# RMS-norm row statistics moved from ScalarE to VectorE, a prescaled averaging matrix, and a regrouped final scale and store

A Trainium2 kernel in Tile, reviewed for correctness before it was run.

## The reference

~~~python
import math
import jax, jax.numpy as jnp
from jax import lax
import numpy as np
D_MODEL = 2048
BATCH = 1
SEQ = 256
DEPTH = 1
CHUNK = 64
EPS = 1e-6
S5_GROUPS = 32
S5_GROUP_DIM = 16
S5_WIDTH = S5_GROUPS * S5_GROUP_DIM
S5_STATE = 64
S5_DT_MIN = 1e-3
S5_DT_MAX = 1e-1
HG_HEADS = 6
HG_DK = 128
HG_DV = 128
HG_KEY_WIDTH = HG_HEADS * HG_DK
HG_WIDTH = HG_HEADS * HG_DV
ML_HEADS = 4
ML_DH = 192
ML_WIDTH = ML_HEADS * ML_DH
ML_CONV = 4
MIX_WIDTH = S5_WIDTH + HG_WIDTH + ML_WIDTH
N_BRANCH = 3
FFN_DIM = 5632
FFN_CONV = 3
IN_WIDTHS = (S5_WIDTH,
             HG_KEY_WIDTH, HG_KEY_WIDTH,
             HG_WIDTH, HG_WIDTH,
             ML_WIDTH, ML_WIDTH, ML_WIDTH,
             ML_HEADS, ML_HEADS,
             N_BRANCH * D_MODEL)
IN_TOTAL = 12040
kernel_name = "hybrid_s5_hgrn2_mlstm_convffn"
def _split_points():
    pts, acc = [], 0
    for w in IN_WIDTHS[:-1]:
        acc += w
        pts.append(acc)
    return pts
def rms_norm(x, g):
    xf = x.astype(jnp.float32)
    y = xf * lax.rsqrt(jnp.mean(xf * xf, axis=-1, keepdims=True) + EPS)
    return (y * g.astype(jnp.float32)).astype(x.dtype)
def causal_dwconv(x, w, b):
    k, c = w.shape[0], x.shape[-1]
    y = lax.conv_general_dilated(x, w[:, None, :].astype(x.dtype), window_strides=(1,),
                                 padding=((k - 1, 0),), dimension_numbers=('NWC', 'WIO', 'NWC'),
                                 feature_group_count=c)
    return y + b.astype(x.dtype)
def to_chunks(t, n_heads, d):
    bsz, seq = t.shape[0], t.shape[1]
    return t.reshape(bsz, seq // CHUNK, CHUNK, n_heads, d).transpose(1, 0, 3, 2, 4)
def from_chunks(t):
    nc, bsz, h, l, d = t.shape
    return t.transpose(1, 0, 3, 2, 4).reshape(bsz, nc * l, h, d)
def s5_mixer(u, lam_re, lam_im, log_dt, b_re, b_im, c_re, c_im, d_skip, w_glu, b_glu):
    bsz, seq, _ = u.shape
    f32 = jnp.float32
    uf = u.astype(f32).reshape(bsz, seq, S5_GROUPS, S5_GROUP_DIM)
    dt = jnp.exp(log_dt.astype(f32))[:, None]
    lr, li = lam_re.astype(f32), lam_im.astype(f32)
    mag = jnp.exp(lr * dt)
    ar, ai = mag * jnp.cos(li * dt), mag * jnp.sin(li * dt)
    den = lr * lr + li * li
    cr = ((ar - 1.0) * lr + ai * li) / den
    ci = (ai * lr - (ar - 1.0) * li) / den
    br_, bi_ = b_re.astype(f32), b_im.astype(f32)
    bbr = cr[..., None] * br_ - ci[..., None] * bi_
    bbi = cr[..., None] * bi_ + ci[..., None] * br_
    xr = jnp.einsum('bsgp,gnp->bsgn', uf, bbr)
    xi = jnp.einsum('bsgp,gnp->bsgn', uf, bbi)
    ar_f = jnp.broadcast_to(ar, xr.shape)
    ai_f = jnp.broadcast_to(ai, xr.shape)
    def combine(e1, e2):
        a1r, a1i, x1r, x1i = e1
        a2r, a2i, x2r, x2i = e2
        return (a2r * a1r - a2i * a1i, a2r * a1i + a2i * a1r,
                a2r * x1r - a2i * x1i + x2r, a2r * x1i + a2i * x1r + x2i)
    _, _, sr, si = lax.associative_scan(combine, (ar_f, ai_f, xr, xi), axis=1)
    y = (jnp.einsum('bsgn,gpn->bsgp', sr, c_re.astype(f32))
         - jnp.einsum('bsgn,gpn->bsgp', si, c_im.astype(f32))
         + d_skip.astype(f32).reshape(S5_GROUPS, S5_GROUP_DIM) * uf)
    y = jax.nn.gelu(y.reshape(bsz, seq, S5_WIDTH))
    y = y * jax.nn.sigmoid(y @ w_glu.astype(f32) + b_glu.astype(f32))
    return y.astype(u.dtype)
def hgrn2_mixer(q_in, f_in, i_in, g_in, lb, norm_g):
    bsz, seq, _ = q_in.shape
    f32 = jnp.float32
    q = jax.nn.silu(q_in.astype(f32))
    lbf = lb.astype(f32)
    f = lbf + (1.0 - lbf) * jax.nn.sigmoid(f_in.astype(f32))
    logf = jnp.log(f)
    k = 1.0 - f
    v = i_in.astype(f32)
    qc, kc = to_chunks(q, HG_HEADS, HG_DK), to_chunks(k, HG_HEADS, HG_DK)
    vc, gc = to_chunks(v, HG_HEADS, HG_DV), to_chunks(logf, HG_HEADS, HG_DK)
    causal = jnp.tril(jnp.ones((CHUNK, CHUNK), dtype=bool))
    def step(state, xs):
        qb, kb, vb, gb = xs
        cum = jnp.cumsum(gb, axis=2)
        last = cum[:, :, -1:, :]
        inter = jnp.einsum('bhtk,bhkv->bhtv', qb * jnp.exp(cum), state)
        diff = cum[:, :, :, None, :] - cum[:, :, None, :, :]
        decay = jnp.exp(jnp.where(causal[:, :, None], diff, -jnp.inf))
        scores = jnp.einsum('bhtk,bhsk,bhtsk->bhts', qb, kb, decay)
        out = inter + jnp.einsum('bhts,bhsv->bhtv', scores, vb)
        new_state = (jnp.exp(last[:, :, 0, :])[..., None] * state
                     + jnp.einsum('bhsk,bhsv->bhkv', kb * jnp.exp(last - cum), vb))
        return new_state, out
    s0 = jnp.zeros((bsz, HG_HEADS, HG_DK, HG_DV), f32)
    _, o = lax.scan(step, s0, (qc, kc, vc, gc))
    o = rms_norm(from_chunks(o), norm_g.reshape(HG_HEADS, HG_DV))
    o = o.reshape(bsz, seq, HG_WIDTH) * jax.nn.silu(g_in.astype(f32))
    return o.astype(q_in.dtype)
def mlstm_mixer(cx, v_in, o_in, ig_in, fg_in, conv_w, conv_b, w_qk, b_ig, b_fg, norm_g):
    bsz, seq, _ = cx.shape
    f32 = jnp.float32
    ca = jax.nn.silu(causal_dwconv(cx, conv_w, conv_b)).reshape(bsz, seq, ML_HEADS, ML_DH)
    qk = jnp.einsum('bshd,hde->bshe', ca, w_qk.astype(ca.dtype)).astype(f32)
    q = qk[..., :ML_DH].reshape(bsz, seq, ML_WIDTH)
    k = (qk[..., ML_DH:] * (ML_DH ** -0.5)).reshape(bsz, seq, ML_WIDTH)
    v = v_in.astype(f32)
    ig = (ig_in + b_ig).astype(f32)
    lf = jax.nn.log_sigmoid((fg_in + b_fg).astype(f32))
    qc, kc, vc = to_chunks(q, ML_HEADS, ML_DH), to_chunks(k, ML_HEADS, ML_DH), to_chunks(v, ML_HEADS, ML_DH)
    nch = seq // CHUNK
    icc = ig.reshape(bsz, nch, CHUNK, ML_HEADS).transpose(1, 0, 3, 2)
    fcc = lf.reshape(bsz, nch, CHUNK, ML_HEADS).transpose(1, 0, 3, 2)
    causal = jnp.tril(jnp.ones((CHUNK, CHUNK), dtype=bool))
    def step(carry, xs):
        cmat, nvec, m = carry
        qb, kb, vb, ib, fb = xs
        bcum = jnp.cumsum(fb, axis=-1)
        dmat = jnp.where(causal, bcum[..., :, None] - bcum[..., None, :] + ib[..., None, :], -jnp.inf)
        inter_log = bcum + m[..., None]
        m_t = jnp.maximum(inter_log, jnp.max(dmat, axis=-1))
        w_inter = jnp.exp(inter_log - m_t)
        w_intra = jnp.exp(dmat - m_t[..., None]) * jnp.einsum('bhtd,bhsd->bhts', qb, kb)
        num = (w_inter[..., None] * jnp.einsum('bhtk,bhkv->bhtv', qb, cmat)
               + jnp.einsum('bhts,bhsv->bhtv', w_intra, vb))
        den = w_inter * jnp.einsum('bhtk,bhk->bht', qb, nvec) + jnp.sum(w_intra, axis=-1)
        h = num / jnp.maximum(jnp.abs(den), jnp.exp(-m_t))[..., None]
        m_new = m_t[..., -1]
        decay = jnp.exp(bcum[..., -1] + m - m_new)
        ws = jnp.exp(bcum[..., -1:] - bcum + ib - m_new[..., None])
        c_new = decay[..., None, None] * cmat + jnp.einsum('bhs,bhsk,bhsv->bhkv', ws, kb, vb)
        n_new = decay[..., None] * nvec + jnp.einsum('bhs,bhsk->bhk', ws, kb)
        return (c_new, n_new, m_new), h
    init = (jnp.zeros((bsz, ML_HEADS, ML_DH, ML_DH), f32),
            jnp.zeros((bsz, ML_HEADS, ML_DH), f32),
            jnp.zeros((bsz, ML_HEADS), f32))
    _, h = lax.scan(step, init, (qc, kc, vc, icc, fcc))
    h = rms_norm(from_chunks(h), norm_g.reshape(ML_HEADS, ML_DH))
    h = h.reshape(bsz, seq, ML_WIDTH) * jax.nn.sigmoid(o_in.astype(f32))
    return h.astype(cx.dtype)
def conv_ffn(h, w_up, conv_w, conv_b, w_down):
    up = causal_dwconv(h @ w_up, conv_w, conv_b)
    a, b = up[..., :FFN_DIM], up[..., FFN_DIM:]
    return (jax.nn.silu(a) * b) @ w_down
def setup_inputs(seed: int = 0) -> dict:
    key = jax.random.key(seed)
    ks = jax.random.split(key, 32)
    f32 = jnp.float32
    L, G, N, P = DEPTH, S5_GROUPS, S5_STATE, S5_GROUP_DIM
    def nrm(k, shape, scale):
        return scale * jax.random.normal(k, shape, f32)
    n_idx = jnp.arange(N, dtype=f32)
    return {
        'x': nrm(ks[0], (BATCH, SEQ, D_MODEL), 1.0),
        'mix_norm': 1.0 + nrm(ks[1], (L, D_MODEL), 0.02),
        'w_in': nrm(ks[2], (L, D_MODEL, IN_TOTAL), D_MODEL ** -0.5),
        's5_lam_re': -0.5 + nrm(ks[3], (L, G, N), 0.01),
        's5_lam_im': math.pi * n_idx + nrm(ks[4], (L, G, N), 0.01),
        's5_log_dt': jax.random.uniform(ks[5], (L, G), f32, math.log(S5_DT_MIN), math.log(S5_DT_MAX)),
        's5_b_re': nrm(ks[6], (L, G, N, P), (2 * P) ** -0.5),
        's5_b_im': nrm(ks[7], (L, G, N, P), (2 * P) ** -0.5),
        's5_c_re': nrm(ks[8], (L, G, P, N), N ** -0.5),
        's5_c_im': nrm(ks[9], (L, G, P, N), N ** -0.5),
        's5_d': nrm(ks[10], (L, S5_WIDTH), 1.0),
        's5_w_glu': nrm(ks[11], (L, S5_WIDTH, S5_WIDTH), S5_WIDTH ** -0.5),
        's5_b_glu': nrm(ks[12], (L, S5_WIDTH), 0.02),
        'hg_lower_bounds': nrm(ks[13], (L, HG_KEY_WIDTH), 1.0),
        'hg_norm': 1.0 + nrm(ks[14], (L, HG_WIDTH), 0.02),
        'ml_conv_w': nrm(ks[15], (L, ML_CONV, ML_WIDTH), 0.5),
        'ml_conv_b': nrm(ks[16], (L, ML_WIDTH), 0.02),
        'ml_w_qk': nrm(ks[17], (L, ML_HEADS, ML_DH, 2 * ML_DH), ML_DH ** -0.5),
        'ml_b_ig': nrm(ks[18], (L, ML_HEADS), 0.1),
        'ml_b_fg': jnp.linspace(3.0, 6.0, ML_HEADS, dtype=f32)[None, :] + nrm(ks[19], (L, ML_HEADS), 0.01),
        'ml_norm': 1.0 + nrm(ks[20], (L, ML_WIDTH), 0.02),
        'w_branch': nrm(ks[21], (L, MIX_WIDTH, D_MODEL), (MIX_WIDTH / N_BRANCH) ** -0.5),
        'w_out': nrm(ks[22], (L, D_MODEL, D_MODEL), D_MODEL ** -0.5),
        'ffn_norm': 1.0 + nrm(ks[23], (L, D_MODEL), 0.02),
        'ffn_w_up': nrm(ks[24], (L, D_MODEL, 2 * FFN_DIM), D_MODEL ** -0.5),
        'ffn_conv_w': nrm(ks[25], (L, FFN_CONV, 2 * FFN_DIM), FFN_CONV ** -0.5),
        'ffn_conv_b': nrm(ks[26], (L, 2 * FFN_DIM), 0.02),
        'ffn_w_down': nrm(ks[27], (L, FFN_DIM, D_MODEL), FFN_DIM ** -0.5),
        'final_norm': 1.0 + nrm(ks[28], (D_MODEL,), 0.02),
    }
def reference(x, mix_norm, w_in, s5_lam_re, s5_lam_im, s5_log_dt, s5_b_re, s5_b_im, s5_c_re, s5_c_im,
              s5_d, s5_w_glu, s5_b_glu, hg_lower_bounds, hg_norm, ml_conv_w, ml_conv_b, ml_w_qk,
              ml_b_ig, ml_b_fg, ml_norm, w_branch, w_out, ffn_norm, ffn_w_up, ffn_conv_w, ffn_conv_b,
              ffn_w_down, final_norm):
    lbs = jax.nn.softmax(hg_lower_bounds.astype(jnp.float32), axis=0)
    lbs = jnp.cumsum(lbs, axis=0) - lbs[0:1]
    splits = _split_points()
    r_a, r_b = S5_WIDTH, S5_WIDTH + HG_WIDTH
    for l in range(DEPTH):
        h = rms_norm(x, mix_norm[l])
        (u_a, q_b, f_b, i_b, og_b, cx_c, v_c, o_c, ig_c, fg_c, gates) = jnp.split(h @ w_in[l], splits, axis=-1)
        y_a = s5_mixer(u_a, s5_lam_re[l], s5_lam_im[l], s5_log_dt[l], s5_b_re[l], s5_b_im[l],
                       s5_c_re[l], s5_c_im[l], s5_d[l], s5_w_glu[l], s5_b_glu[l])
        y_b = hgrn2_mixer(q_b, f_b, i_b, og_b, lbs[l], hg_norm[l])
        y_c = mlstm_mixer(cx_c, v_c, o_c, ig_c, fg_c, ml_conv_w[l], ml_conv_b[l], ml_w_qk[l],
                          ml_b_ig[l], ml_b_fg[l], ml_norm[l])
        wb = w_branch[l]
        g_a, g_b, g_c = (gates[..., :D_MODEL], gates[..., D_MODEL:2 * D_MODEL], gates[..., 2 * D_MODEL:])
        merged = (jax.nn.sigmoid(g_a) * (y_a @ wb[:r_a])
                  + jax.nn.sigmoid(g_b) * (y_b @ wb[r_a:r_b])
                  + jax.nn.sigmoid(g_c) * (y_c @ wb[r_b:]))
        x = x + merged @ w_out[l]
        x = x + conv_ffn(rms_norm(x, ffn_norm[l]), ffn_w_up[l], ffn_conv_w[l], ffn_conv_b[l], ffn_w_down[l])
    return rms_norm(x, final_norm)
_first_inputs = setup_inputs
def setup_inputs(seed=0):
    import zlib
    import numpy as np
    out = dict(_first_inputs(seed))
    spreads = {}
    factors = {'mix_norm': 3.129,
     's5_lam_re': 64.0,
     's5_lam_im': 30.752,
     's5_log_dt': 32.408,
     's5_b_re': 44.208,
     's5_b_im': 44.712,
     's5_c_re': 43.576,
     's5_c_im': 43.92,
     's5_b_glu': 64.0,
     'hg_norm': 8.0,
     'ml_conv_b': 3.147,
     'ml_b_ig': 64.0,
     'ml_norm': 64.0,
     'ffn_norm': 11.756,
     'ffn_conv_b': 11.839,
     'final_norm': 7.458}
    for name, (base, spread) in spreads.items():
        noise = np.random.default_rng([zlib.crc32(name.encode()), seed]).standard_normal(out[name].shape)
        drawn = base * np.exp(spread * noise) if base else spread * noise
        out[name] = __import__('jax').numpy.asarray(drawn.astype(out[name].dtype))
    for name, factor in factors.items():
        out[name] = (out[name] * factor).astype(out[name].dtype)
    return out
_narrow_inputs = setup_inputs
def setup_inputs(seed=0):
    out = dict(_narrow_inputs(seed))
    wider = {'s5_w_glu': 3.14, 's5_b_glu': 5.24, 'hg_norm': 5.31, 'final_norm': 3.08}
    for name, times in wider.items():
        mean = out[name].mean()
        out[name] = (mean + times * (out[name] - mean)).astype(out[name].dtype)
    return out
_drawn_inputs = setup_inputs
def setup_inputs(seed=0):
    import zlib
    import numpy as np
    out = dict(_drawn_inputs(seed))
    spreads = {}
    factors = {}
    for name, (base, spread) in spreads.items():
        noise = np.random.default_rng([zlib.crc32(name.encode()), seed]).standard_normal(out[name].shape)
        drawn = base * np.exp(spread * noise) if base else spread * noise
        out[name] = __import__('jax').numpy.asarray(drawn.astype(out[name].dtype))
    for name, factor in factors.items():
        out[name] = (out[name] * factor).astype(out[name].dtype)
    return out
~~~

## The kernel before

This version passed the check below.

Parts that the change does not touch are left out, as marked.

~~~python
import math
from contextlib import ExitStack
import numpy as np
import concourse.bass as bass
import concourse.tile as tile
from concourse import mybir
from concourse._compat import with_exitstack
F32 = mybir.dt.float32
F32R = mybir.dt.float32r
I32 = mybir.dt.int32
AF = mybir.ActivationFunctionType
ALU = mybir.AluOpType
MULT, ADD, SUB, MAX, MIN = ALU.mult, ALU.add, ALU.subtract, ALU.max, ALU.min
LN_EXP = "natural_log_exp_and_others"
TABLES = {AF.Ln: 1, AF.Exp: 1, AF.Sigmoid: 2, AF.Silu: 3, AF.Gelu_apprx_tanh: 4}
P = 128
T = 256
D = 2048
KT = D // P
NT = 2
EPS = 1e-6
S5W, HW, MW = 512, 768, 768
HEADS = 6
MH, MD = 4, 192
FF = 5632
FT = FF // P
RAW = 2112
COLS = {}
def _columns():
    at = 0
    for name, n in (("mix", KT), ("lre", 16), ("lim", 16), ("ldt", 16), ("ffn", KT), ("fin", KT),
                    ("s5d", 4), ("bglu", 4), ("lb", 6), ("hgn", 6), ("cw", 24), ("cb", 6), ("mln", 6),
                    ("fw", 3 * 2 * FT), ("fb", 2 * FT), ("gb", 2)):
        COLS[name] = (at, n)
        at += n
    return at
NCOL = _columns()
class Clock:
    def __init__(self):
        self.t = {"pe": 0.0, "act": 0.0, "dve": 0.0, "pool": 0.0}
        self.table = None
    def run(self, eng, after, cost):
        self.t[eng] = max(self.t[eng], after + 0.07) + cost
        return self.t[eng]
def width(ap):
    n = 1
# ... lines 47 to 50 left out
def hybrid_trunk(ctx: ExitStack, tc: tile.TileContext, a, dbg=None, stop=None):
    nc = tc.nc
    ctx.enter_context(tc.manual_schedule())
    pool = ctx.enter_context(tc.tile_pool(name="sb", bufs=1))
    psum = ctx.enter_context(tc.tile_pool(name="ps", bufs=1, space=bass.MemoryType.PSUM))
    ck = Clock()
    POWERS_AT, SCALED_AT = 34.0, 45.0
    ready = {}
    def sb(shape, dt, tag, bufs=1, name=None):
        return pool.tile(shape, dt, tag=tag, bufs=bufs, name=name or tag)
    def page(i, shape, dt=F32, name=None):
        return pool.tile(shape, dt, tag=f"pg{i}", bufs=1, name=name or f"pg{i}")
    def scratch(shape=(P, T), dt=F32, name="tk"):
        return pool.tile(list(shape), dt, tag="tk", bufs=8, name=name)
    def small(shape, name, dt=F32, bufs=1):
        return pool.tile(list(shape), dt, tag="sm_" + name, bufs=bufs, name=name)
    def main_ps():
        return psum.tile([P, 512], F32, tag="mp", bufs=4, name="mp")
    opened = []
    def ring():
        opened.append([psum.tile([P, 512], F32, tag="xp", bufs=4, name="xp"), False])
        return opened[-1][0]
    def side(n=1):
        while not all(opened[k - 4][1] for k in range(len(opened), len(opened) + n) if k >= 4):
            yield "wait"
        got = []
# ... lines 77 to 84 left out
    def act(out, in_, func, after=0.0, **kw):
# ... lines 86 to 88 left out
        ck.table = table or ck.table
        return ck.run("act", after, 0.18 + 0.00086 * width(in_) + 0.1 * len(kw) + load)
    def cost(eng, n, per):
        return (0.2 if n <= 64 else 0.15 + per * n) if eng == "dve" else 0.35 if n <= 64 else 0.3 + 2 * per * n
    def tt(out, in0, in1, op, after=0.0, eng="dve"):
        e = nc.vector if eng == "dve" else nc.gpsimd
        e.tensor_tensor(out=out, in0=in0, in1=in1, op=op)
        return ck.run(eng, after, cost(eng, width(out), 0.00104))
    def ts(out, in0, s1, op0, s2=None, op1=None, after=0.0, eng="dve"):
        e = nc.vector if eng == "dve" else nc.gpsimd
        if op1 is None:
            e.tensor_scalar(out=out, in0=in0, scalar1=s1, scalar2=None, op0=op0)
        else:
            e.tensor_scalar(out=out, in0=in0, scalar1=s1, scalar2=s2, op0=op0, op1=op1)
        return ck.run(eng, after, cost(eng, width(out), 0.0008))
    def stt(out, in0, s, in1, op0, op1, after=0.0):
        nc.vector.scalar_tensor_tensor(out=out, in0=in0, scalar=s, in1=in1, op0=op0, op1=op1)
        return ck.run("dve", after, cost("dve", width(out), 0.00104))
    def scan(out, d0, d1, init, op0, op1, after=0.0):
        nc.vector.tensor_tensor_scan(out=out, data0=d0, data1=d1, initial=init, op0=op0, op1=op1)
        return ck.run("dve", after, 0.13 + 0.00215 * width(out))
    def mm(out, lhsT, rhs, start, stop, after=0.0):
        nc.tensor.matmul(out, lhsT, rhs, start=start, stop=stop)
        n = width(rhs)
        t = ck.t["pe"]
        cost = 0.004 + 0.000445 * n if lhsT.dtype == F32R else max(0.224, 0.00168 * n)
        if after <= t:
            after = t - 0.07
        return ck.run("pe", after, cost)
    def transpose(out, in_, ident, after=0.0):
        nc.tensor.transpose(out, in_, ident)
        return ck.run("pe", max(after, ck.t["pe"]) - 0.07, 0.11)
    def f32(ap):
        return ap.bitcast(F32)
    def bc(ap, shape):
        return ap.broadcast_to(shape)
    def rsqrt_steps(v, shape, tag, bufs=1):
        r, w = small(shape, tag + "_r", bufs=bufs), small(shape, tag + "_w", bufs=bufs)
        nc.scalar.preload_act_table_set(LN_EXP)
        t = act(w, v, AF.Ln)
        t = act(r, w, AF.Exp, scale=-0.5, after=t)
        yield from until("dve", t)
        stt(w, r, -0.5, r, MULT, MULT)
        tt(w, w, v, MULT)
        return r, stt(r, w, 1.5, r, ADD, MULT)
    cols = sb([P, NCOL], F32, "cols")
    ident = sb([P, P], F32, "ident")
    ones = sb([P, P], F32, "ones")
    eps = sb([P, 1], F32, "eps")
    def col(name, i=0, n=1):
        at, _ = COLS[name]
        return cols[:, at + i:at + i + n]
    HX = sb([P, 2, KT, T], F32R, "HX")
    HH, HL = HX[:, 0], HX[:, 1]
    R1 = sb([P, T], F32, "R1")
    ACC = sb([P, T], F32, "ACC")
    r1c = sb([P, NT], F32, "r1c")
    def half(i, name):
        return pool.tile([P, 8, T], F32, tag=f"m8{i}", bufs=1, name=name)
    jobs = []
    def add_job(src, ncol, subs, need=None, before=None):
        jobs.append(dict(src=src, ncol=ncol, subs=subs, need=need, before=before))
        return jobs[-1]
    def load(job, part=None):
        if "raw" not in job:
            job["raw"] = sb([P, RAW], F32, "raw", bufs=3)
        for i, (c0, n) in enumerate(job.get("pieces") or [(0, job["ncol"])]):
            if part is None or i == part:
                nc.sync.dma_start(out=job["raw"][:, c0:c0 + n], in_=job["src"][:, c0:c0 + n])
    def split(job, c0, n):
        raw = job["raw"]
        wh = sb([P, RAW // 2], F32R, "wh", bufs=3)
        wl = sb([P, RAW // 2], F32R, "wl", bufs=3)
        t = act(wh[:, :n], raw[:, c0:c0 + n], AF.Copy)
        t = tt(wl[:, :n], raw[:, c0:c0 + n], f32(wh[:, :n]), SUB, after=t)
        return wh, wl, t
    gens = []
    margin = [0.0]
    rank = {"r1": 0, "s5": 1, "hg": 2, "ml": 3}
    def pump(upto=None):
        moved = True
        while moved:
            moved = False
            for g in list(gens):
                if upto is None and max(ck.t["dve"], ck.t["act"]) > ck.t["pe"] + LEAD:
                    return
                if upto is not None and rank[g[0]] > rank[upto]:
                    continue
                try:
                    if next(g[1]) != "wait":
                        moved = True
                        break
                except StopIteration:
                    gens.remove(g)
                    moved = True
                    break
    def drain(name, key=None):
        def open_yet():
            return key not in ready if key else any(g[0] == name for g in gens)
        margin[0] = 0.0
        while open_yet():
            before = dict(ck.t)
            pump(upto=name)
            if before == ck.t and open_yet():
                late = max(ck.t.values())
                if min(ck.t.values()) < late:
                    ck.t = dict.fromkeys(ck.t, late)
                else:
                    raise RuntimeError(f"{name} waits for what never comes")
        margin[0] = MARGIN
    def until(eng, t):
        while ck.t[eng] < t + (margin[0] if eng == "pe" else 0.0):
            yield "wait"
    def wait_for(*names):
        while not all(n in ready for n in names):
            yield "wait"
        return max(ready[n] for n in names)
    LOAD, SPLIT, LEAD, MARGIN = 3, 2, 2.25, 0.6
    FIRST = (6.0, 8.5, 9.6, 10.4, 13.0, 15.5, 18.5, 21.0, 24.0, 26.5, 28.5, 31.0)
    def run_jobs():
        subs = [(j, k) for j, job in enumerate(jobs) for k in range(len(job["subs"]))]
        loaded = [2]
        parts = {}
        late = []
        def load_to(j):
            while loaded[0] <= min(j, len(jobs) - 1):
                load(jobs[loaded[0]])
                loaded[0] += 1
        def split_to(i):
            while len(parts) <= min(i, len(subs) - 1):
                j, k = subs[len(parts)]
                job = jobs[j]
                load_to(j)
                c0, n, _ = job["subs"][k]
                parts[len(parts)] = split(job, c0, n)
        def step_all(its):
            left = []
# ... lines 226 to 234 left out
        split_to(SPLIT - 1)
        for i, (j, k) in enumerate(subs):
            job = jobs[j]
            if k == 0 and job["need"]:
                drain(*job["need"])
            if k == 0 and job["before"]:
                job["before"]()
            if job.get("flush") == k:
                while late:
                    late = step_all(late)
            for e in ("act", "dve"):
# ... lines 246 to 249 left out
            parts[i] = None
            ck.t["pe"] = max(ck.t["pe"], FIRST[i] if i < len(FIRST) else t)
            work = job["subs"][k][2](wh, wl)
            first, evac = True, None
            while evac is None:
                try:
                    next(work)
                except StopIteration as end:
                    evac = end.value or []
                if first:
                    late = step_all(late)
                    first = False
                pump()
            late += [f() for f in evac]
        while late:
            late = step_all(late)
    def form_a(src, moving, evac, nk=KT, need=None, before=None, flush=False, early=False, wide=False):
        st = {}
        def finish():
            yield from evac(st["ps"].rearrange("p (x t) -> p x t", x=2) if wide else st["ps"][:, :T])
            if early:
                shut(st["ps"])
        def sub(k0, n, first, last):
# ... lines 273 to 295 left out
            return fn
        at = 0
        for c0 in range(0, nk, 16):
            m = min(16, nk - c0)
            subs = []
            for s0 in range(0, m, 8):
                n = min(8, m - s0)
                subs.append((s0 * P, n * P, sub(c0 + s0, n, c0 + s0 == 0, c0 + s0 + n == nk)))
            job = add_job(src[:, at:at + m * P], m * P, subs, need if c0 == 0 else None, before if c0 == 0 else None)
            if flush and c0 + m == nk:
                job["flush"] = len(subs) - 1
            at += m * P
    def form_b(src2, evac, n=T, need=None):
        st = {}
        def sub(k0, first, last):
            def fn(wh, wl):
# ... lines 312 to 324 left out
                if last:
                    return [lambda i=i: evac(st["ps"][i][:, :n], i) for i in range(NT)]
            return fn
        for c in range(2):
            add_job(src2[c], 8 * n, [(s * 4 * n, 4 * n, sub(8 * c + 4 * s, c + s == 0, c + s == 2)) for s in range(2)],
                    need=need if c == 0 else None)
    def first_products(w, evacs):
        st = {}
        def sub(g, ms):
            def fn(wh, wl):
                if g == 0:
                    for m in ms:
                        st[m] = main_ps()
                for j, m in enumerate(ms):
                    if j:
                        yield
                    ps = st[m][:, :T]
                    for i, (x, k) in enumerate([(x, k) for x in (0, 2, 1) for k in range(4)]):
                        c = (j * 4 + k) * P
                        mm(ps, (wl if x == 2 else wh)[:, c:c + P], HX[:, x % 2, 4 * g + k, :], g == 0 and i == 0,
# ... lines 345 to 361 left out
    def project():
        w = a["w_in"]
        n = 0
        def evac_u(m):
            def f(ps):
                yield from wait_for("r1")
                if m == 0:
                    v["u"] = page(7, [P, 4, T], name="u")
                ready[f"u{m}"] = tt(v["u"][:, m, :].rearrange("p (x t) -> p x t", x=2), pairs(ps), pairs(R1), MULT,
                                    after=ck.t["pe"] - 2.6)
            return f
        def evac_act(key, pg, m, count, func):
            def f(ps):
                yield from wait_for("r1")
                if m == 0:
                    v[key] = page(pg, [P, count, T], name=key)
                x = scratch(name="pr")
                tt(x, ps, R1, MULT, after=ck.t["pe"] - 2.6)
                yield
                ready[f"{key}{m}"] = act(v[key][:, m, :], x, func)
# ... lines 382 to 451 left out
    def s5_parameters():
# ... lines 453 to 543 left out
        CB = page(13, [P, 1536], name="s5c")
        CM = page(15, [P, 1024 + P], name="s5ca")
        BA = page(11, [P, 1536], name="s5ba")
# ... lines 547 to 551 left out
    def s5():
# ... lines 553 to 555 left out
        H = T // 2
# ... lines 557 to 739 left out
    def hgrn():
# ... lines 741 to 771 left out
        SC = page(10, [P, 12, P], name="sc")
        EB = [page(p, [P, 2, 6 * P], name="hge") for p in (11, 3)]
        KB = [page(p, [P, 12, P], name="kp") for p in (12, 6)]
        SXM = page(13, [P, 6 * P + 7 * 64], name="sx")
        SX = SXM[:, :6 * P].rearrange("p (h t) -> p h t", t=P)
# ... lines 777 to 794 left out
        for lev in range(8):
            B = 1 << lev
            n = N6 // (2 * B)
            E, KP = EB[lev % 2], KB[lev % 2]
# ... lines 799 to 861 left out
        for g in range(3):
# ... lines 863 to 873 left out
            for j in range(4):
                u = 4 * g + j
                junk = scratch([P, P], name="junk")
                t = act(junk, ps[:, j, :], AF.Square, accum_out=ssq[:, u:u + 1])
            yield
        yield from until("dve", t)
        ts(ssq, ssq, 1.0 / P, MULT, EPS, ADD)
        yield from until("act", ck.t["dve"])
        r, t = yield from rsqrt_steps(ssq, [P, 12], "hgr")
        yield
        for u in range(12):
            h, i = divmod(u, 2)
            vs = slice(h * P, (h + 1) * P)
            t = stt(yt[:, i, vs], ops[u // 4][:, u % 4, :], r[:, u:u + 1], og[:, i, vs], MULT, MULT)
            if u % 2:
                yield
# ... lines 890 to 892 left out
    def to_channels(yt, gname, pgh, pgl, key):
# ... lines 894 to 896 left out
        for g in range(3):
# ... lines 898 to 905 left out
            for j in range(2):
                m = 2 * g + j
                t = act(yh[:, m, :], ps[:, j, :], AF.Copy, scale=col(gname, m))
            yield from until("dve", t)
            for j in range(2):
                m = 2 * g + j
                stt(yl[:, m, :], ps[:, j, :], col(gname, m), f32(yh[:, m, :]), MULT, SUB)
            shut(bank)
            yield
    def ml_conv():
        for m in range(6):
            yield from wait_for(f"cx{m}")
            cx = v["cx"]
            cv = scratch(name="cv")
            t = act(cv, cx[:, m, 3:], AF.Identity, scale=col("cw", 4 * m + 3), bias=col("cb", m), after=ready[f"cx{m}"])
            yield from until("dve", t)
            for j in range(3):
                t = stt(cv, cx[:, m, j:j + T], col("cw", 4 * m + j), cv, MULT, ADD)
            yield from until("act", t)
            ready[f"ca{m}"] = act(cx[:, m, 3:], cv, AF.Silu)
            yield
    def ml_gates():
# ... lines 928 to 936 left out
        for i in range(2):
            nc.gpsimd.dma_start(out=v["wqk"][i], in_=a["w_qk"][i])
        nc.gpsimd.dma_start(out=v["cmask"], in_=a["cmask"])
        nc.gpsimd.dma_start(out=v["sel"], in_=a["sel"])
        nc.gpsimd.memset(rows[:, 5, :], 0.0)
        for x in v["qk"]:
            nc.gpsimd.memset(x[64:128, 1::2, :], 0.0)
        bank = ps = yield from side()
        for x in range(2):
# ... lines 946 to 949 left out
        yield from until("act", tp)
        act(ig, ps[0:4, 0:T], AF.Identity, bias=col("gb", 0)[0:4])
        t = act(fg, ps[0:4, T:2 * T], AF.Identity, bias=col("gb", 1)[0:4])
        shut(bank)
        yield from until("dve", t)
        t = ts(lf, fg, 0.0, MIN)
        ta = act(fg, fg, AF.Abs, after=t)
        ta = act(fg, fg, AF.Exp, scale=-1.0, after=ta)
        ta = act(fg, fg, AF.Ln, bias=1.0, after=ta)
        yield from until("dve", ta)
        tt(lf, lf, fg, SUB, after=ta)
        scan(F, bc(ones[0:4, 0:1], [4, T]), lf, 0.0, MULT, ADD)
        yield
        A = ig
# ... lines 964 to 973 left out
        v["ac"], v["em"], v["G"] = small([P, 8], "mlac"), small([P, 8], "mlem"), rows[:, 5, :]
        act(v["em"], ps[:, 0:8], AF.Exp, scale=-1.0)
        ready["mlg"] = act(v["ac"], ps[:, 8:16], AF.Copy)
        shut(bank)
    def ml_head(h):
# ... lines 979 to 990 left out
        yield
        act(qk[0:64, 3, :], pq[0][64:128, T:2 * T], AF.Copy, scale=MD ** -0.5)
        tk = act(qk[:, 2, :], pq[1][:, 0:T], AF.Copy, scale=MD ** -0.5)
        shut(*pq)
        yield
# ... lines 996 to 1000 left out
        cmask = v["cmask"]
        stt(w[:, :T], ps[:, :T], ac[:, h:h + 1], cmask, ADD, MIN)
        t = stt(w[:, T:], ps[:, P:T], ac[:, 4 + h:5 + h], cmask[:, :P], ADD, MIN)
        shut(bank)
        yield from until("act", t)
        te = act(w, w, AF.Exp)
        yield from until("pe", tk)
        bank = ps = yield from side()
# ... lines 1009 to 1026 left out
        for i in range(2):
            junk = scratch([P, MD], name="junk")
            act(junk, ps[:, i, 0:MD], AF.Square, accum_out=ssq[:, i:i + 1])
        t = act(dd, ps[:, :, MD], AF.Abs)
# ... lines 1031 to 1034 left out
        tt(s2, s2, dd, MULT)
        t = ts(s2, s2, 1.0 / MD, MULT, EPS, ADD)
        yield from until("act", t)
        r, t = yield from rsqrt_steps(s2, [P, 2], "mlr", bufs=2)
        tt(dd, dd, r, MULT)
        for i in range(2):
            t = stt(v["yct"][:, i, h * MD:(h + 1) * MD], ps[:, i, 0:MD], dd[:, i:i + 1], so[:, i, h * MD:(h + 1) * MD], MULT, MULT)
        shut(bank)
        ready[f"ml{h}"] = t
# ... lines 1044 to 1047 left out
    merged = {}
    def gate_tile(src, m, key, at=None, wide=False):
        def evac(ps):
            if at is None:
                s = scratch(name="gate")
            else:
                if key == "a" and m == 4:
                    yield from wait_for("us2")
                if (m - 4 if key == "a" else m) % 6 == 0:
                    merged["page", m // 6] = page(at[m // 6], [P, 6, T], name="gates")
                s = merged["page", 0 if key == "a" else m // 6][:, m % 6, :]
            merged[key, m] = s
            if wide:
                total(s, ps)
                tt(s, s, R1, MULT)
            else:
                tt(s, ps, R1, MULT, after=ck.t["pe"] - 2.6)
            yield
            act(s, s, AF.Sigmoid)
        form_a(src, h_parts, evac, wide=wide)
    def branch_job(src, ms, nk, key, need):
        subs = []
        per = max(1, 8 // nk)
        for s0 in range(0, len(ms), per):
            group = ms[s0:s0 + per]
            def fn(wh, wl, group=group):
                yh, yl = v["y" + key + "h"], v["y" + key + "l"]
                out = []
                yield
                for j, m in enumerate(group):
                    ps = main_ps()[:, :T]
                    for k in range(nk):
                        c = (j * nk + k) * P
                        mm(ps, wh[:, c:c + P], yh[:, k, :], k == 0, False)
                        mm(ps, wh[:, c:c + P], yl[:, k, :], False, False)
                        mm(ps, wl[:, c:c + P], yh[:, k, :], False, k == nk - 1)
                    out.append(lambda ps=ps, m=m: evac(ps, m))
                return out
            subs.append((s0 * nk * P, len(group) * nk * P, fn))
        def evac(ps, m):
            s = merged.pop((key, m))
            if key == "a":
                if m % 8 == 0:
                    merged["t", m // 8] = half(m // 8, "merged")
                ready[f"ba{m}"] = tt(merged["t", m // 8][:, m % 8, :], ps, s, MULT, after=ck.t["pe"] - 2.6)
                return
            dst = merged["t", m // 8][:, m % 8, :]
            tt(s, ps, s, MULT, after=ck.t["pe"] - 2.6)
            t = tt(dst, dst, s, ADD)
            yield
            if key == "c":
                if m == 0:
                    v["m"] = [page(p, [P, 2, 3, T], F32R, name="m") for p in (7, 10, 11, 12, 13, 14)]
                x = m_parts(m)
                t = act(x[:, 0], dst, AF.Copy, after=t)
                yield
                tt(x[:, 1], dst, f32(x[:, 0]), SUB, after=t)
        add_job(src, len(ms) * nk * P, subs, need=need)
    def m_parts(k):
        return v["m"][k // 3][:, :, k % 3, :]
    def squares(x, m):
        sq = scratch(name="sq")
        t = act(sq, x, AF.Square)
        if m == 0:
            nc.gpsimd.tensor_copy(out=ACC, in_=sq)
            ck.run("pool", t, 0.3)
        elif m < KT - 1:
            tt(ACC, ACC, sq, ADD, eng="pool", after=t)
        return sq
    def row_stats(terms):
        bank = yield from side()
        ps = bank[:, :T]
        for i, x in enumerate(terms):
            mm(ps, ones, x, i == 0, i == len(terms) - 1)
        yield
        r, var, w = scratch(name="rs"), scratch(name="var"), scratch(name="rw")
        t = act(w, ps, AF.Ln, scale=1.0 / D, bias=eps[:, 0:1], after=ck.t["pe"])
        ts(var, ps, 1.0 / D, MULT, EPS, ADD, after=ck.t["pe"])
        shut(bank)
        t = act(r, w, AF.Exp, scale=-0.5, after=t)
        yield
        stt(w, r, -0.5, r, MULT, MULT, after=t)
        tt(w, w, var, MULT)
        stt(R1, w, 1.5, r, ADD, MULT)
    def table_for_ln():
        nc.scalar.preload_act_table_set(LN_EXP)
    def w_out_tiles():
        def before():
            v["x"] = []
            for i in range(2):
                v["x"].append(half(i, "x2"))
                nc.gpsimd.dma_start(out=v["x"][i], in_=a["x"][:, 8 * i:8 * i + 8, :])
            ready.pop("r1")
        def evac(m):
            def f(ps):
                x = v["x"][m // 8][:, m % 8, :]
                t = tt(x, x, ps[:, 0], ADD, after=ck.t["pe"] - 2.6)
                t = tt(x, x, ps[:, 1], ADD)
                yield
                act(HH[:, m, :], x, AF.Copy, scale=col("ffn", m))
                sq = squares(x, m)
                yield
                stt(HL[:, m, :], x, col("ffn", m), f32(HH[:, m, :]), MULT, SUB)
                if m == KT - 1:
                    def stats(t=ck.t["act"]):
                        yield from until("pe", t)
                        yield from row_stats([ACC, sq])
                        ready["r2"] = ck.t["dve"]
                    gens.append(("r1", stats()))
            return f
        for m in range(KT):
            form_a(a["w_out"][m], m_parts, evac(m), before=before if m == 0 else table_for_ln if m == 8 else None, flush=m == 0,
                   wide=True)
    gp = {}
    def ffn_up():
        def conv(ps, ch, keep):
            yield from wait_for("r2")
            up, y = scratch(name="up"), scratch(name="upc")
            total(up, ps)
            tt(up, up, R1, MULT)
            yield
            act(y, up, AF.Identity, scale=col("fw", 3 * ch + 2), bias=col("fb", ch))
            yield
            stt(y[:, 1:], up[:, :T - 1], col("fw", 3 * ch + 1), y[:, 1:], MULT, ADD)
            stt(y[:, 2:], up[:, :T - 2], col("fw", 3 * ch), y[:, 2:], MULT, ADD)
            yield
            keep["y"] = y
        def evac_a(j):
            def f(ps):
                k = {}
                yield from conv(ps, j, k)
                act(k["y"], k["y"], AF.Silu)
                gp["a", j] = k["y"]
            return f
        def evac_b(j):
            def f(ps):
                k = {}
                yield from conv(ps, FT + j, k)
                y = k["y"]
                if j % 3 == 0:
                    gp[j // 3] = page(j // 3, [P, 2, 3, T], F32R, name="g")
                tt(y, y, gp.pop(("a", j)), MULT)
                yield
                x = g_parts(j)
                act(x[:, 0], y, AF.Copy)
                yield
                tt(x[:, 1], y, f32(x[:, 0]), SUB)
            return f
        for j in range(FT):
            form_a(a["w_up"][2 * j], h_parts, evac_a(j), flush=j == 0, wide=True)
            form_a(a["w_up"][2 * j + 1], h_parts, evac_b(j), wide=True)
    def g_parts(k):
        return gp[k // 3][:, :, k % 3, :]
    def w_down_tiles():
        def evac(m):
            def f(ps):
                x = v["x"][m // 8][:, m % 8, :]
                if m < KT - 1:
                    tt(x, x, ps[:, 0], ADD, after=ck.t["pe"] - 2.6)
                    tt(x, x, ps[:, 1], ADD)
                else:
                    tt(x, x, ps, ADD, after=ck.t["pe"])
                if m < KT - 1:
                    yield
                sq = squares(x, m)
                if m < KT - 1:
                    yield
                    act(x, x, AF.Copy, scale=col("fin", m))
                else:
                    yield from row_stats([ACC, sq])
            return f
        for m in range(KT):
            form_a(a["w_down"][m], g_parts, evac(m), nk=FT, before=table_for_ln if m == 8 else None, flush=m == 0,
                   wide=m < KT - 1)
    def finish():
        at = 0
        for g, n in enumerate((1, 2, 2, 3, 4, 4)):
            i, o = divmod(at, 8)
            x = v["x"][i][:, o:o + n, :]
            if at + n == KT:
                tt(x[:, :n - 1, :], x[:, :n - 1, :], bc(R1.unsqueeze(1), [P, n - 1, T]), MULT, eng="pool")
                stt(x[:, n - 1, :], x[:, n - 1, :], col("fin", KT - 1), R1, MULT, MULT)
            else:
                tt(x, x, bc(R1.unsqueeze(1), [P, n, T]), MULT)
            (nc.sync, nc.scalar)[g % 2].dma_start(out=a["out"][:, at:at + n, :], in_=x)
            at += n
    def first_norm(load_to, split_to):
        xs = [half(i, "xT") for i in range(2)]
        def piece(p):
            return xs[p // 2][:, 4 * (p % 2):4 * (p % 2) + 4, :]
        nc.gpsimd.memset(ones, 1.0)
        nc.gpsimd.memset(eps, EPS)
        params = s5_parameters()
        next(params)
        nc.sync.dma_start(out=cols[:, :4 * KT], in_=a["cols"][:, :4 * KT])
        load(jobs[0], 0)
        for p in range(4):
            (nc.sync if p else nc.scalar).dma_start(out=piece(p), in_=a["x"][:, 4 * p:4 * p + 4, :])
            if p == 0:
                table_for_ln()
                for i in range(1, 4):
                    load(jobs[0], i)
            elif p == 1:
                load(jobs[1])
            else:
                load_to(p)
        for _ in range(8):
            mm(main_ps()[:, :T], ones, bc(ones[:, 0:1], [P, T]), True, True)
        next(params)
        sums = []
        def square(p):
            sq = page(p, [P, 4, T], name="sq0")
            act(sq, piece(p), AF.Square)
            tt(sq[:, 0:2], sq[:, 0:2], sq[:, 2:4], ADD)
            tt(sq[:, 0], sq[:, 0], sq[:, 1], ADD)
            sums.append(sq[:, 0])
        split_to(0)
        done = 0
        for p in range(4):
            for m in range(4 * p, 4 * p + 4):
                x = xs[m // 8][:, m % 8, :]
                if m % 4 == 0:
                    ts(HH[:, m, :], x, col("mix", m), MULT)
                else:
                    act(HH[:, m, :], x, AF.Copy, scale=col("mix", m))
                if m in (11, 15):
                    y = scratch(name="xm")
                    ts(y, x, col("mix", m), MULT, eng="pool")
                    tt(HL[:, m, :], y, f32(HH[:, m, :]), SUB, eng="pool")
                else:
                    stt(HL[:, m, :], x, col("mix", m), f32(HH[:, m, :]), MULT, SUB)
            for _ in jobs[p]["subs"]:
                split_to(done)
                done += 1
                if done == 8:
                    square(0)
            if p == 0:
                nc.scalar.dma_start(out=cols[:, 4 * KT:], in_=a["cols"][:, 4 * KT:])
                nc.scalar.dma_start(out=ident, in_=a["ident"])
        split_to(done)
        square(1)
        split_to(done + 1)
        square(2)
        square(3)
        s5_modulus()
        for _ in params:
            pass
        ck.t = {"pe": 6.0, "act": 31.0, "dve": 33.0, "pool": 45.0}
        return sums
    def first_stats(sums):
# ... lines 1298 to 1302 left out
        for i in range(NT):
            transpose(ps[:, i * P:(i + 1) * P], R1[:, i * P:(i + 1) * P], ident)
        yield from until("act", ck.t["pe"])
        ready["r1"] = act(r1c, ps.rearrange("p (i t) -> p i t", i=NT)[:, :, 0], AF.Copy)
# ... lines 1307 to 1312 left out
    n, rest, evac_tok = project()
    def gate_pair(key, base, ms, src, nk, need):
        for m in ms:
            gate_tile(a["w_in"][base + m], m, key, wide=key != "a")
        branch_job(src, ms, nk, key, need)
    for m in range(8):
        gate_tile(a["w_in"][n + m], m, "a", (3, 3) if m >= 4 else None)
# ... lines 1320 to 1352 left out
_NAMES = ("x", "cols", "ident", "hmask", "cmask", "sel", "s5b", "s5bl", "s5c", "w_in", "w_vg", "w_glu", "w_qk",
          "w_ba", "w_bb", "w_bc", "w_out", "w_up", "w_down")
def _layouts(i):
    f = np.float32
# ... lines 1357 to 1364 left out
    o = {}
    o["x"] = np.asarray(i["x"])[0].T.reshape(KT, P, T).transpose(1, 0, 2)
    w = np.asarray(i["w_in"])[0]
    at = np.cumsum([0, S5W, HW, HW, HW, HW, MW, MW, MW, MH, MH])
    u, q, fg, iv, og, cx, mv, mo, ig, fo = (w[:, at[n]:at[n + 1]] for n in range(10))
    o["w_in"] = np.concatenate([stationary(u), stationary(fg), stationary(q), streamed(iv), stationary(cx),
                                streamed(mv[:, T:]), streamed(og), streamed(mo), stationary(w[:, at[10]:])])
    o["w_in"][:4] = o["w_in"][:4].reshape(4, P, 4, 512).transpose(2, 1, 0, 3).reshape(4, P, D)
    vg = np.concatenate([mv[:, :T], ig, fo], axis=1)
# ... lines 1374 to 1376 left out
    def branch(w, per):
        k = w.shape[0] // P
        return w.reshape(k, P, KT // per, per, P).transpose(2, 1, 3, 0, 4).reshape(KT // per, P, per * k * P)
    o["w_ba"], o["w_bb"], o["w_bc"] = branch(wb[:S5W], 4), branch(wb[S5W:S5W + HW], 2), branch(wb[S5W + HW:], 2)
    o["w_out"] = stationary(np.asarray(i["w_out"])[0])
    up = stationary(np.asarray(i["ffn_w_up"])[0])
    o["w_up"] = up.reshape(2, FT, P, D).transpose(1, 0, 2, 3).reshape(2 * FT, P, D)
    o["w_down"] = stationary(np.asarray(i["ffn_w_down"])[0])
    qk = np.asarray(i["ml_w_qk"])[0]
    qk = np.concatenate([qk[..., :MD], qk[..., MD + P:], qk[..., MD:MD + P]], axis=-1)
    wq = np.zeros((MH, 2, P, 2 * MD), f)
    for h in range(MH):
        at = 64 * (h % 2)
        wq[h].reshape(2 * P, 2 * MD)[at:at + MD] = qk[h]
    o["w_qk"] = wq.reshape(2, 4, P, 2 * MD).transpose(0, 2, 1, 3)
    b = np.zeros((3, 32, 4, 2, 4, P), f)
    c, bl = np.zeros((P, 2, 16, 32), f), np.zeros((P, 2, 16, 32), f)
    for r, (bn, cn) in enumerate((("s5_b_re", "s5_c_re"), ("s5_b_im", "s5_c_im"))):
        bw, cw = np.asarray(i[bn])[0], np.asarray(i[cn])[0]
        for g in range(32):
# ... lines 1397 to 1401 left out
    parts = {
        "mix": column(i["mix_norm"][0]), "ffn": column(i["ffn_norm"][0]), "fin": column(i["final_norm"]),
        "lre": column(i["s5_lam_re"][0]), "lim": column(i["s5_lam_im"][0]),
        "ldt": column(np.repeat(np.asarray(i["s5_log_dt"])[0], 64)),
# ... lines 1406 to 1408 left out
        "cb": column(i["ml_conv_b"][0]), "mln": column(i["ml_norm"][0]),
        "fw": np.asarray(i["ffn_conv_w"])[0].reshape(3, 2 * FT, P).transpose(2, 1, 0).reshape(P, 6 * FT),
        "fb": column(i["ffn_conv_b"][0]),
    }
# ... lines 1413 to 1427 left out
def kernel(**inputs):
# ... lines 1429 to 1432 left out
    aps = {n: nc.dram_tensor(n, x.shape, mybir.dt.from_np(x.dtype), kind="ExternalInput").ap() for n, x in arrays.items()}
    aps["out"] = nc.dram_tensor("out_0_dram", (P, KT, T), F32, kind="ExternalOutput").ap()
# ... lines 1435 to 1440 left out
~~~

## The change

The change takes the reciprocal square root of the row norms off ScalarE, so that `row_stats` needs no Ln and Exp and the kernel needs no table preloads around the norms. A constant matrix `mean` holding 1/D makes the matmul deliver the mean square directly. VectorE then forms a starting value, applies one Newton step and writes `R1`. The final scale and store runs in new groups, the scale entirely on VectorE, with a smaller last group so that the tail after the last norm is shorter.

~~~diff
--- before.py
+++ after.py
@@ -133,9 +133,9 @@
         return r, stt(r, w, 1.5, r, ADD, MULT)
     cols = sb([P, NCOL], F32, "cols")
     ident = sb([P, P], F32, "ident")
     ones = sb([P, P], F32, "ones")
-    eps = sb([P, 1], F32, "eps")
+    mean = sb([P, P], F32, "mean")
     def col(name, i=0, n=1):
         at, _ = COLS[name]
         return cols[:, at + i:at + i + n]
     HX = sb([P, 2, KT, T], F32R, "HX")
@@ -1117,21 +1117,17 @@
     def row_stats(terms):
         bank = yield from side()
         ps = bank[:, :T]
         for i, x in enumerate(terms):
-            mm(ps, ones, x, i == 0, i == len(terms) - 1)
+            mm(ps, mean, x, i == 0, i == len(terms) - 1)
         yield
-        r, var, w = scratch(name="rs"), scratch(name="var"), scratch(name="rw")
-        t = act(w, ps, AF.Ln, scale=1.0 / D, bias=eps[:, 0:1], after=ck.t["pe"])
-        ts(var, ps, 1.0 / D, MULT, EPS, ADD, after=ck.t["pe"])
+        r, w = scratch(name="rs"), scratch(name="rw")
+        ts(r, ps, EPS, ADD, -0.5, MULT, after=ck.t["pe"])
+        yield
+        stt(w, r, -0.5, r, MULT, MULT)
+        stt(w, ps, EPS, w, ADD, MULT)
         shut(bank)
-        t = act(r, w, AF.Exp, scale=-0.5, after=t)
-        yield
-        stt(w, r, -0.5, r, MULT, MULT, after=t)
-        tt(w, w, var, MULT)
         stt(R1, w, 1.5, r, ADD, MULT)
-    def table_for_ln():
-        nc.scalar.preload_act_table_set(LN_EXP)
     def w_out_tiles():
         def before():
             v["x"] = []
             for i in range(2):
@@ -1155,9 +1151,9 @@
                         ready["r2"] = ck.t["dve"]
                     gens.append(("r1", stats()))
             return f
         for m in range(KT):
-            form_a(a["w_out"][m], m_parts, evac(m), before=before if m == 0 else table_for_ln if m == 8 else None, flush=m == 0,
+            form_a(a["w_out"][m], m_parts, evac(m), before=before if m == 0 else None, flush=m == 0,
                    wide=True)
     gp = {}
     def ffn_up():
         def conv(ps, ch, keep):
@@ -1216,36 +1212,39 @@
                 else:
                     yield from row_stats([ACC, sq])
             return f
         for m in range(KT):
-            form_a(a["w_down"][m], g_parts, evac(m), nk=FT, before=table_for_ln if m == 8 else None, flush=m == 0,
+            form_a(a["w_down"][m], g_parts, evac(m), nk=FT, flush=m == 0,
                    wide=m < KT - 1)
     def finish():
         at = 0
-        for g, n in enumerate((1, 2, 2, 3, 4, 4)):
+        for g, n in enumerate((1, 2, 3, 4, 4, 2)):
             i, o = divmod(at, 8)
-            x = v["x"][i][:, o:o + n, :]
-            if at + n == KT:
-                tt(x[:, :n - 1, :], x[:, :n - 1, :], bc(R1.unsqueeze(1), [P, n - 1, T]), MULT, eng="pool")
-                stt(x[:, n - 1, :], x[:, n - 1, :], col("fin", KT - 1), R1, MULT, MULT)
-            else:
-                tt(x, x, bc(R1.unsqueeze(1), [P, n, T]), MULT)
-            (nc.sync, nc.scalar)[g % 2].dma_start(out=a["out"][:, at:at + n, :], in_=x)
-            at += n
+            while n:
+                m = min(n, 8 - o)
+                x = v["x"][i][:, o:o + m, :]
+                if at + m == KT:
+                    if m > 1:
+                        tt(x[:, :m - 1, :], x[:, :m - 1, :], bc(R1.unsqueeze(1), [P, m - 1, T]), MULT)
+                    stt(x[:, m - 1, :], x[:, m - 1, :], col("fin", KT - 1), R1, MULT, MULT)
+                else:
+                    tt(x, x, bc(R1.unsqueeze(1), [P, m, T]), MULT)
+                (nc.sync, nc.scalar)[g % 2].dma_start(out=a["out"][:, at:at + m, :], in_=x)
+                at, n = at + m, n - m
+                i, o = divmod(at, 8)
     def first_norm(load_to, split_to):
         xs = [half(i, "xT") for i in range(2)]
         def piece(p):
             return xs[p // 2][:, 4 * (p % 2):4 * (p % 2) + 4, :]
         nc.gpsimd.memset(ones, 1.0)
-        nc.gpsimd.memset(eps, EPS)
+        nc.gpsimd.memset(mean, 1.0 / D)
         params = s5_parameters()
         next(params)
         nc.sync.dma_start(out=cols[:, :4 * KT], in_=a["cols"][:, :4 * KT])
         load(jobs[0], 0)
         for p in range(4):
             (nc.sync if p else nc.scalar).dma_start(out=piece(p), in_=a["x"][:, 4 * p:4 * p + 4, :])
             if p == 0:
-                table_for_ln()
                 for i in range(1, 4):
                     load(jobs[0], i)
             elif p == 1:
                 load(jobs[1])
~~~

## The check

The check is the build for the chip, then a run in the instruction-level simulator with its race detector on. The run must end, and the outputs must be finite and agree with the reference within bounds. The ways it can end:

A. it passes
B. a data race: two accesses to the same memory (SBUF, PSUM or DRAM) that nothing orders, a PSUM bank conflict among them
C. a semaphore race: a wait that different increments can meet, or an increment or clear that is not ordered with a wait and can change what the wait sees
D. deadlock or hang: instructions wait on each other for ever, whether the build finds the cycle, the simulator stops, or the run times out
E. NaN or inf turns up in an output or on the way
F. wrong values: finite, but they differ from the reference by more than the check allows
G. a read of memory that was never written or still holds another tile's data, or an access out of bounds
H. the build refuses the kernel: no space, an operand or instruction that the hardware rules do not allow, or a check of the builder such as low-precision accumulation
I. the chip stops the program with an error

## The review, before the run

**Least trusted: the starting value in `row_stats`.** By the helper's signature, `ts(r, ps, EPS, ADD, -0.5, MULT, ...)` means scalar1=EPS, op0=add, scalar2=-0.5, op1=mult. With v = ps + EPS it gives r = -0.5·v. The old code gave r = exp(-0.5·ln v), which is v^-0.5. The constant -0.5 looks like an exponent, but the operator multiplies.

The following lines are a correct Newton step for a start near v^-0.5:
- `stt(w, r, -0.5, r, MULT, MULT)` gives -0.5r².
- `stt(w, ps, EPS, w, ADD, MULT)` gives -0.5·v·r².
- `stt(R1, w, 1.5, r, ADD, MULT)` gives (1.5 - 0.5·v·r²)·r.

With r = -0.5v the result is R1 = -0.5v·(1.5 - 0.125v³). One step cannot repair that start.

**Following the numbers.**
- First norm (`first_stats` is not shown, but presumably calls `row_stats`): x is unit normal, so v ≈ 1 and R1 ≈ -0.69 instead of 1. Every projection has the wrong sign and scale, but stays finite.
- Second norm: `ml_norm` is about 64 and `hg_norm` about 8. After the gates, `w_branch` and `w_out`, x has an rms of about 24, so v ≈ 580. Then R1 ≈ 0.0625·v⁴ ≈ 7e9; the right value is about 0.04.
- FFN: x·`ffn` (≈ 280) times R1 gives `up` ≈ 2e12. `silu(a)*b` is about 1e24, and so is x after `w_down`.
- `squares` then forms about 1e48, above the fp32 limit of 3.4e38. `ACC` and `sq` become inf, `ps` becomes inf, and `R1` becomes inf or NaN.
- `finish` multiplies x by `R1`, so the output is not finite.

The margin is wide. Even without overflow in the square, the last R1 grows as v⁴. It overflows once x has an rms near 1e5, which a second-norm v of only about 2 already produces. The symptom is therefore inf or NaN rather than merely finite wrong values.

**Checked and found safe.**
- `mean`: Pool writes it with `memset(mean, 1.0 / D)` before any matmul reads it, and Tile orders the two. 1/2048 is exact in fp32. The scale factor is applied once, since both former `1.0 / D` uses are gone.
- `ps`: both VectorE reads come before `shut(bank)`. The second `stt` has one PSUM input and one SBUF input, which the Trainium skill's "PSUM — Partial Sum Buffer" page permits. In-place `w` is elementwise at the same addresses.
- Scratch: two `tk` tiles replace three, and each is written before it is read. The count of yields in `row_stats` is unchanged, so the drain loop has no new wait.
- `R1`: it has the same single writer as before. Tile orders its readers, and all semaphores are Tile's.
- Tables: the visible `table_for_ln` calls all go with its definition. `rsqrt_steps` keeps its own preload. Silu and Sigmoid already rely on automatic loads.
- `finish`: the groups 1, 2, 3, 4, 4, 2 sum to 16. The group at 6 splits at the half boundary into 6–7 and 8–9. The last group starts at 14 with m = 2: tile 14 is multiplied by `R1`, and tile 15 also by `fin`. Tiles 0–14 had `fin` applied in `w_down_tiles`. No slice leaves its half, and `divmod(16, 8)` is never used to index.
- Pool no longer shares the last group, so there is one engine fewer to order there.

**Doubtful: SBUF space.** `mean` takes 512 bytes per partition where `eps` took very little. `HX`, the pages, `raw`, `wh`/`wl`, the halves and scratch add up to roughly 205–206 KiB. The small tiles in the hidden lines could make this tight, but 512 bytes probably fits.

Chances: A 3%, B 1%, C 1%, D 2%, E 74%, F 11%, G 1%, H 6%, I 1%.

Forecast: E.

## The result

The version produced NaN or inf.

~~~text
NonfiniteError: dt.float32@x2_7940_set:[[2048, 128], [1, 256]]_acted has 32766 nonfinite elements, 99.993896484375%
~~~

## The repair

A later version passed the same check. Against the failing version:

~~~diff
--- before.py
+++ after.py
@@ -128,19 +128,19 @@
         t = act(w, v, AF.Ln)
         t = act(r, w, AF.Exp, scale=-0.5, after=t)
         yield from until("dve", t)
         stt(w, r, -0.5, r, MULT, MULT)
         tt(w, w, v, MULT)
         return r, stt(r, w, 1.5, r, ADD, MULT)
     cols = sb([P, NCOL], F32, "cols")
     ident = sb([P, P], F32, "ident")
     ones = sb([P, P], F32, "ones")
-    mean = sb([P, P], F32, "mean")
+    eps = sb([P, 1], F32, "eps")
     def col(name, i=0, n=1):
         at, _ = COLS[name]
         return cols[:, at + i:at + i + n]
     HX = sb([P, 2, KT, T], F32R, "HX")
     HH, HL = HX[:, 0], HX[:, 1]
     R1 = sb([P, T], F32, "R1")
     ACC = sb([P, T], F32, "ACC")
     r1c = sb([P, NT], F32, "r1c")
     def half(i, name):
@@ -1112,27 +1112,31 @@
             nc.gpsimd.tensor_copy(out=ACC, in_=sq)
             ck.run("pool", t, 0.3)
         elif m < KT - 1:
             tt(ACC, ACC, sq, ADD, eng="pool", after=t)
         return sq
     def row_stats(terms):
         bank = yield from side()
         ps = bank[:, :T]
         for i, x in enumerate(terms):
-            mm(ps, mean, x, i == 0, i == len(terms) - 1)
+            mm(ps, ones, x, i == 0, i == len(terms) - 1)
         yield
-        r, w = scratch(name="rs"), scratch(name="rw")
-        ts(r, ps, EPS, ADD, -0.5, MULT, after=ck.t["pe"])
+        r, var, w = scratch(name="rs"), scratch(name="var"), scratch(name="rw")
+        t = act(w, ps, AF.Ln, scale=1.0 / D, bias=eps[:, 0:1], after=ck.t["pe"])
+        ts(var, ps, 1.0 / D, MULT, EPS, ADD, after=ck.t["pe"])
+        shut(bank)
+        t = act(r, w, AF.Exp, scale=-0.5, after=t)
         yield
-        stt(w, r, -0.5, r, MULT, MULT)
-        stt(w, ps, EPS, w, ADD, MULT)
-        shut(bank)
+        stt(w, r, -0.5, r, MULT, MULT, after=t)
+        tt(w, w, var, MULT)
         stt(R1, w, 1.5, r, ADD, MULT)
+    def table_for_ln():
+        nc.scalar.preload_act_table_set(LN_EXP)
     def w_out_tiles():
         def before():
             v["x"] = []
             for i in range(2):
                 v["x"].append(half(i, "x2"))
                 nc.gpsimd.dma_start(out=v["x"][i], in_=a["x"][:, 8 * i:8 * i + 8, :])
             ready.pop("r1")
         def evac(m):
             def f(ps):
@@ -1146,19 +1150,19 @@
                 stt(HL[:, m, :], x, col("ffn", m), f32(HH[:, m, :]), MULT, SUB)
                 if m == KT - 1:
                     def stats(t=ck.t["act"]):
                         yield from until("pe", t)
                         yield from row_stats([ACC, sq])
                         ready["r2"] = ck.t["dve"]
                     gens.append(("r1", stats()))
             return f
         for m in range(KT):
-            form_a(a["w_out"][m], m_parts, evac(m), before=before if m == 0 else None, flush=m == 0,
+            form_a(a["w_out"][m], m_parts, evac(m), before=before if m == 0 else table_for_ln if m == 8 else None, flush=m == 0,
                    wide=True)
     gp = {}
     def ffn_up():
         def conv(ps, ch, keep):
             yield from wait_for("r2")
             up, y = scratch(name="up"), scratch(name="upc")
             total(up, ps)
             tt(up, up, R1, MULT)
             yield
@@ -1207,19 +1211,19 @@
                     yield
                 sq = squares(x, m)
                 if m < KT - 1:
                     yield
                     act(x, x, AF.Copy, scale=col("fin", m))
                 else:
                     yield from row_stats([ACC, sq])
             return f
         for m in range(KT):
-            form_a(a["w_down"][m], g_parts, evac(m), nk=FT, flush=m == 0,
+            form_a(a["w_down"][m], g_parts, evac(m), nk=FT, before=table_for_ln if m == 8 else None, flush=m == 0,
                    wide=m < KT - 1)
     def finish():
         at = 0
         for g, n in enumerate((1, 2, 3, 4, 4, 2)):
             i, o = divmod(at, 8)
             while n:
                 m = min(n, 8 - o)
                 x = v["x"][i][:, o:o + m, :]
                 if at + m == KT:
@@ -1230,26 +1234,27 @@
                     tt(x, x, bc(R1.unsqueeze(1), [P, m, T]), MULT)
                 (nc.sync, nc.scalar)[g % 2].dma_start(out=a["out"][:, at:at + m, :], in_=x)
                 at, n = at + m, n - m
                 i, o = divmod(at, 8)
     def first_norm(load_to, split_to):
         xs = [half(i, "xT") for i in range(2)]
         def piece(p):
             return xs[p // 2][:, 4 * (p % 2):4 * (p % 2) + 4, :]
         nc.gpsimd.memset(ones, 1.0)
-        nc.gpsimd.memset(mean, 1.0 / D)
+        nc.gpsimd.memset(eps, EPS)
         params = s5_parameters()
         next(params)
         nc.sync.dma_start(out=cols[:, :4 * KT], in_=a["cols"][:, :4 * KT])
         load(jobs[0], 0)
         for p in range(4):
             (nc.sync if p else nc.scalar).dma_start(out=piece(p), in_=a["x"][:, 4 * p:4 * p + 4, :])
             if p == 0:
+                table_for_ln()
                 for i in range(1, 4):
                     load(jobs[0], i)
             elif p == 1:
                 load(jobs[1])
             else:
                 load_to(p)
         for _ in range(8):
             mm(main_ps()[:, :T], ones, bc(ones[:, 0:1], [P, T]), True, True)
         next(params)
~~~

## Which parts matter

Each of these was run through the same check:

- the repair without its part at lines 1155 to 1155 (from `form_a(a["w_out"][m], m_parts, evac(m), before=before if m == 0 else N`) of the failing version: passed the check
- the repair without its part at lines 1216 to 1216 (from `form_a(a["w_down"][m], g_parts, evac(m), nk=FT, flush=m == 0,`) of the failing version: passed the check
- the repair without its part at lines 1247 to 1247 (from `for i in range(1, 4):`) of the failing version: passed the check

## Why

**The fault.** `row_stats` no longer computes a reciprocal square root. The lines at fault are:

- `ts(r, ps, EPS, ADD, -0.5, MULT, after=ck.t["pe"])`
- the removal of `act(w, ps, AF.Ln, ...)` and `act(r, w, AF.Exp, scale=-0.5, after=t)`

With v = ps + EPS, the old pair gave r = exp(-0.5·ln v) = v^-0.5. The new line gives r = -0.5·v. The remaining lines are a correct Newton step, w = -0.5·v·r² and R1 = (1.5 + w)·r. They only polish a start that is already close. From this start they give R1 = -0.5v·(1.5 - 0.125v³), which for large v is about 0.0625·v⁴.

**How the message comes about.** For v = 1 the result is about -0.69, which is wrong but finite. After `w_out`, x is scaled mainly by `ml_norm` (factor 64), and an estimate of its rms is about 24. Then v ≈ 580 and R1 ≈ 7e9, where about 0.04 is right. `ffn` is near 11.8, so `up` is about 2e12. The product `tt(y, y, gp.pop(("a", j)), MULT)` is about 1e24, and so is x after `w_down`.

`act(sq, x, AF.Square)` in `squares` then forms about 1e48, beyond the fp32 limit of 3.4e38. Every element above about 1.8e19 in size becomes inf.

The message fits this. It names an `x2` tile with pattern `[[2048, 128], [1, 256]]`: 128 partitions and one row of T = 256, or 32768 elements, of which 32766 are nonfinite. `_acted` appears to point to an ACT instruction. By the same estimates, x in the `w_out` phase is far too small to overflow. In the `w_down` phase the Square is the first ACT instruction on x. Two survivors out of 32768 are compatible with a spread of very large finite x.

**The repair.** By the arithmetic, what cures it is the restored Ln and Exp, with `eps` as the Ln bias. They give R1 its proper start again, so this is a cure and not a silenced check. The separate `var` and `tt(w, w, var, MULT)` form the same Newton product from the unscaled sum that `ones` delivers. No run separates these lines from one another.

The three runs decide the table preloads. The repair passed without the part at 1155, without that at 1216 and without that at 1247. Each preload, left out alone, is not needed to pass this check. Leaving out all three together is not run.

The regrouped `finish` stays in the passing version, so it is cleared. Returning from `mean` to `ones` undoes a scaling that is arithmetically equivalent, since 1/2048 is exact. Keeping `mean` with a correct start is not run.

**Not settled.** The message does not show which row m was hit. The sizes above are estimates. Whether the first norm also goes through `row_stats` depends on lines left out.

## On a chip

It would do harm on a chip as well: the code itself asks for -0.5·v in place of v^-0.5, so every norm that uses `row_stats` would be wrong, and fp32 squares near 1e48 cannot be held. This rests on the code and on the Trainium skill's "VectorE: DVE Perf Modes" and "ScalarE: Activation LUTs" pages, which say that these engines compute in FP32 (the Square runs on ScalarE); no chip run is shown.

## The review in hindsight

The review was right. The deciding step was to read the operators of the `ts` call literally: "The constant -0.5 looks like an exponent, but the operator multiplies." It then carried the magnitudes forward, to "`squares` then forms about 1e48", instead of stopping at "wrong values". That separated E from F, and the tool's message on an `x2` row through ACT fits the same instruction.

One supporting claim is wrong. The review says x reaches an rms near 1e5 and that this is something "which a second-norm v of only about 2 already produces". At v = 2 its own formula gives R1 = -1·(1.5 - 1) = -0.5. Then `up` is about 8 and x only some tens. It takes v near 4 to reach about 1e5, and v of roughly 150 for the square itself to overflow. The estimate of 580 is above both, so the forecast did not depend on the slip, but the margin was stated too generously.

## What to carry to other kernels

When a transcendental on ScalarE is replaced by VectorE arithmetic, write out the formula that each `op0`/`op1` pair computes and test it at two or three values, including one far from 1. A Newton step that is algebraically right proves nothing about its starting value. When a norm is wrong, follow the magnitude through the products and squares downstream, since a finite scale error here became inf before any output was compared.
